# A change to a kernel

A Trainium2 kernel in raw Bass. Each change is traced through the code before it is run; then its result is given, and at the end why.

## The inputs

From the reference program:

~~~python
D_MODEL = 1024
BATCH = 1
SEQ = 256
DEPTH = 1
DEC_BATCH = 1
DEC_SEQ = 64
PAST_LEN = 256
CHUNK = 64
Q_BLOCK = 128
A_HEADS = 8
A_DH = 64
A_DV = 2 * A_DH
B_HEADS = 16
B_DH = 64
ROPE_THETA = 500000.0
ROPE_DIMS = A_DH // 4
N_GROUPS = 4
EXP_PER_GROUP = 8
N_EXPERTS = N_GROUPS * EXP_PER_GROUP
TOP_K = 2
D_EXPERT = 256
EPS = 1e-6
NEG_INF = -1e30
A_QW = 2 * A_HEADS * A_DH
A_KW = 2 * A_HEADS * A_DH
A_VW = A_HEADS * A_DV
B_W = B_HEADS * B_DH
IN_COLS = A_QW + A_KW + A_VW + 3 * B_W + 2 * D_MODEL
kernel_name = 'hybrid_diffattn_stickbreak_hmoe_stream_step'
_drawn_inputs = setup_inputs
def setup_inputs(seed: int = 0) -> dict:
    key = jax.random.key(seed)
    ks = jax.random.split(key, 32)
    f32 = jnp.float32
    def nrm(k, shape, scale):
        return jax.random.normal(k, shape, dtype=f32) * scale
    D = D_MODEL
    return {
        'x_prompt': nrm(ks[0], (BATCH, SEQ, D), 1.0),
        'x_sample': nrm(ks[1], (DEC_BATCH, DEC_SEQ, D), 1.0),
        'cache_a_k': nrm(ks[2], (DEPTH, DEC_BATCH, PAST_LEN, 2 * A_HEADS, A_DH), 1.0),
        'cache_a_v': nrm(ks[3], (DEPTH, DEC_BATCH, PAST_LEN, A_HEADS, A_DV), 1.0),
        'cache_b_k': nrm(ks[4], (DEPTH, DEC_BATCH, PAST_LEN, B_HEADS, B_DH), 1.0),
        'cache_b_v': nrm(ks[5], (DEPTH, DEC_BATCH, PAST_LEN, B_HEADS, B_DH), 1.0),
        'c_prompt': nrm(ks[6], (BATCH, D), 1.0),
        'c_sample': nrm(ks[7], (DEC_BATCH, D), 1.0),
        'norm1_g': 1.0 + nrm(ks[8], (DEPTH, D), 0.02),
        'norm2_g': 1.0 + nrm(ks[9], (DEPTH, D), 0.02),
        'w_ada': nrm(ks[10], (DEPTH, D, 6 * D), 0.5 * D ** -0.5),
        'b_ada': nrm(ks[11], (DEPTH, 6 * D), 0.02),
        'w_in': nrm(ks[12], (DEPTH, D, IN_COLS), D ** -0.5),
        'a_qnorm_g': 1.0 + nrm(ks[13], (DEPTH, A_DH), 0.02),
        'a_knorm_g': 1.0 + nrm(ks[14], (DEPTH, A_DH), 0.02),
        'a_lam_q1': nrm(ks[15], (DEPTH, A_DH), 0.1),
        'a_lam_k1': nrm(ks[16], (DEPTH, A_DH), 0.1),
        'a_lam_q2': nrm(ks[17], (DEPTH, A_DH), 0.1),
        'a_lam_k2': nrm(ks[18], (DEPTH, A_DH), 0.1),
        'a_subln_g': 1.0 + nrm(ks[19], (DEPTH, A_DV), 0.02),
        'w_oa': nrm(ks[20], (DEPTH, A_VW, D), A_VW ** -0.5),
        'w_ob': nrm(ks[21], (DEPTH, B_W, D), B_W ** -0.5),
        'w_out': nrm(ks[22], (DEPTH, D, D), D ** -0.5),
        'w_rg': nrm(ks[23], (DEPTH, D, N_GROUPS), D ** -0.5),
        'b_rg': nrm(ks[24], (DEPTH, N_GROUPS), 0.01),
        'w_re': nrm(ks[25], (DEPTH, D, N_EXPERTS), D ** -0.5),
        'b_re': nrm(ks[26], (DEPTH, N_EXPERTS), 0.01),
        'w1': nrm(ks[27], (DEPTH, N_EXPERTS, D, D_EXPERT), D ** -0.5),
        'w3': nrm(ks[28], (DEPTH, N_EXPERTS, D, D_EXPERT), D ** -0.5),
        'w2': nrm(ks[29], (DEPTH, N_EXPERTS, D_EXPERT, D), D_EXPERT ** -0.5),
    }
def setup_inputs(seed=0):
    import zlib
    import numpy as np
    out = dict(_drawn_inputs(seed))
    spreads = {}
    factors = {'cache_b_k': 7.11,
     'cache_b_v': 3.284,
     'norm1_g': 3.039,
     'norm2_g': 6.121,
     'a_qnorm_g': 8.0,
     'a_knorm_g': 2.926,
     'a_lam_q1': 7.977,
     'a_lam_k1': 8.0,
     'a_lam_q2': 8.0,
     'a_lam_k2': 8.0,
     'a_subln_g': 8.0,
     'b_rg': 8.0,
     'b_re': 8.0,
     'cache_a_k': 8.0,
     'cache_a_v': 8.0}
    for name, (base, spread) in spreads.items():
        noise = np.random.default_rng([zlib.crc32(name.encode()), seed]).standard_normal(out[name].shape)
        drawn = base * np.exp(spread * noise) if base else spread * noise
        out[name] = __import__('jax').numpy.asarray(drawn.astype(out[name].dtype))
    for name, factor in factors.items():
        out[name] = (out[name] * factor).astype(out[name].dtype)
    return out
~~~

## The kernel

This version passes the check below. Parts that the changes do not touch are left out, as marked.

~~~python
from contextlib import ExitStack
import numpy as np
import concourse.bass as bass
from concourse import mybir
P = 128
D = 1024
KD = D // P
SEQ, DEC, PAST = 256, 64, 256
TOK = SEQ + DEC
TILES = 3
PADDED = TILES * P
A_HEADS, B_PAIRS = 8, 8
GROUPS, PER_GROUP = 4, 8
EXPERTS = GROUPS * PER_GROUP
FE = 256
SLOTS = 64
MAX_ROUNDS = TOK // SLOTS
EPS = 1e-6
NEG = -1e30
LAM_INIT = 0.2
ADA_COLS = 256
UNIT = 3 * P
MIX_COLS = 256
ALU = mybir.AluOpType
ACT = mybir.ActivationFunctionType
AX = mybir.AxisListType.X
# ... lines 27 to 30 left out
C_ID, C_TRI, C_LT, C_ROPEC, C_ROPES = 0, 128, 256, 384, 432
C_TOK, C_THR, C_W4, C_W8, C_E = 480, 483, 488, 492, 500
C_ALL = 532
# ... lines 34 to 52 left out
def rows_of(t):
    return P if t < 2 else DEC
def build(nc, t_in, t_out):
    g = t_in
    ctx = ExitStack()
    with ctx:
        def sem(name):
            return ctx.enter_context(nc.semaphore(name))
        top = nc.sbuf_base
        end = top + nc.sbuf_bytes_remaining
        def place(name, shape, dt, at):
            assert at + 4 * int(np.prod(shape[1:])) <= end, name
            return nc.alloc_sbuf_tensor_at(name, shape, dt, offset=at)
        cursor = [(top + 31) // 32 * 32]
        def take(name, shape, dt=F32):
            at = cursor[0]
            cursor[0] += (4 * int(np.prod(shape[1:])) + 31) // 32 * 32
            return place(name, shape, dt, at)
# ... lines 71 to 73 left out
        before = cst[:, C_LT:C_LT + P]
# ... lines 75 to 157 left out
        cursor[0] = hT_at
        h2tok = take("h2tok", [P, TILES, D])
        xn2 = place("xn2", [P, TILES, D], F32, cursor[0])
        ya = take("ya", [P, TILES, D])
        yb = h2tok
        xg = [take(f"xg{j}", [SLOTS, D]) for j in range(2)]
        xgT = [take(f"xgT{j}", [P, KD, SLOTS]) for j in range(2)]
# ... lines 165 to 190 left out
        M = take("M", [P, TILES, EXPERTS])
# ... lines 192 to 199 left out
        tab = take("tab", [SLOTS, EXPERTS, 3])
        tab_i = take("tab_i", [SLOTS, EXPERTS, 2], U32)
        idx = [take(f"idx{j}", [SLOTS, 1], U32) for j in range(2)]
        row_idx = [take(f"row_idx{j}", [SLOTS, 1], U32) for j in range(2)]
        assert cursor[0] <= end, (cursor[0], end)
        ps = ctx.enter_context(nc.psum_tensor("ps", [P, 8, 512], F32))
        h2_dram = nc.dram_tensor("h2_rows", [PADDED, D], F32).ap()
        tab_dram = nc.dram_tensor("slot_table", [MAX_ROUNDS * SLOTS * EXPERTS, 3], F32).ap()
        y_dram = nc.dram_tensor("expert_rows", [1 + 2 * TOK, D], F32).ap()
        small_in = sem("small_in"); rows_in = sem("rows_in"); x_in = sem("x_in"); router_in = sem("router_in")
        setup_done = sem("setup_done"); zero_ready = sem("zero_ready")
        c_act = sem("c_act"); c_dve = sem("c_dve"); vecT_done = sem("vecT_done"); vec_ready = sem("vec_ready")
        raw_loaded = [sem(f"raw_loaded{j}") for j in range(2)]
# ... lines 213 to 229 left out
        a_oT = sem("a_oT"); a_ohi = sem("a_ohi"); a_olo = sem("a_olo")
        b_cache = [sem(f"b_cache{j}") for j in range(2)]
        b_q = sem("b_q"); b_k = sem("b_k"); b_vp = sem("b_vp")
        b_q_out = sem("b_q_out"); b_k_out = sem("b_k_out"); b_v_out = sem("b_v_out")
        b_tk = sem("b_tk"); b_tk_out = sem("b_tk_out"); b_tc = sem("b_tc"); b_tc_out = sem("b_tc_out")
        b_stored = [sem(f"b_stored{j}") for j in range(2)]
        b_z = sem("b_z"); b_zero = sem("b_zero"); b_l = sem("b_l"); b_sp = sem("b_sp"); b_spm = sem("b_spm")
        b_c = sem("b_c"); b_w = sem("b_w"); b_wm = sem("b_wm"); b_o = sem("b_o"); b_ohi = sem("b_ohi"); b_olo = sem("b_olo")
        x_g = sem("x_g"); x_o = sem("x_o"); x_e = sem("x_e"); x_sig = sem("x_sig"); x_mix = sem("x_mix")
        m_hi = sem("m_hi"); m_ready = sem("m_ready")
        gb_done = sem("gb_done"); gb_ready = sem("gb_ready")
        o_done = sem("o_done"); o_added = sem("o_added")
        h2_ready = sem("h2_ready"); r_T = sem("r_T"); r_rows = sem("r_rows"); h2_stored = sem("h2_stored")
        r_log = sem("r_log"); r_sub = sem("r_sub"); r_exp = sem("r_exp"); r_e2 = sem("r_e2"); r_e2x = sem("r_e2x")
        r_M = sem("r_M"); r_rank = sem("r_rank"); r_pos = sem("r_pos"); rounds_ready = sem("rounds_ready")
        tab_zero = sem("tab_zero"); tab_put = sem("tab_put"); tab_in = sem("tab_in"); tab_ready = sem("tab_ready")
        ew_loaded = [sem(f"ew_loaded{q}") for q in range(4)]
        ew_used = [sem(f"ew_used{q}") for q in range(4)]
        idx_set = sem("idx_set")
        gathered = [sem(f"gathered{j}") for j in range(2)]
        e_T = [sem(f"e_T{j}") for j in range(2)]
        e_xT = [sem(f"e_xT{j}") for j in range(2)]
        e_h = [sem(f"e_h{j}") for j in range(2)]
        e_exp = [sem(f"e_exp{j}") for j in range(2)]
        e_hid = [sem(f"e_hid{j}") for j in range(2)]
        e_y = [sem(f"e_y{j}") for j in range(2)]
        e_out_a = [sem(f"e_out_a{j}") for j in range(2)]
        e_out_v = [sem(f"e_out_v{j}") for j in range(2)]
        y_stored = [sem(f"y_stored{j}") for j in range(2)]
        back = sem("back"); y_done = sem("y_done"); stored = sem("stored")
        S_A, S_MIXA, S_B, S_MIXB, S_OUT = 0, 8, 16, 24, 32
# ... lines 261 to 263 left out
        def f32(ap):
            return ap.bitcast(F32)
        block = ctx.enter_context(nc.Block())
        @block.sync
        def _(sp):
# ... lines 269 to 274 left out
            def load_ada(c, j, wait):
                for s, v in wait:
                    sp.wait_ge(s, v)
                sp.dma_start(raw[j][:, :, 0:ADA_COLS], w_ada3[:, :, bass.ds(c * ADA_COLS, ADA_COLS)]).then_inc(raw_loaded[j], 48)
            load_ada(0, 0, [])
            load_ada(1, 1, [])
            sp.dma_start(x_sb[:, 0:2, :], g["x_prompt"][0].rearrange("(t p) d -> p t d", p=P)).then_inc(x_in, 16)
            sp.dma_start(x_sb[0:DEC, 2, :], g["x_sample"][0]).then_inc(x_in, 16)
            for n, name in enumerate(("a_lam_q1", "a_lam_k1", "a_lam_q2", "a_lam_k2")):
                sp.dma_start(lam_rows[:, n, :], g[name].partition_broadcast(P)).then_inc(rows_in, 16)
            for n in range(4):
# ... lines 286 to 295 left out
            def load_unit(base, h, j):
                for n in range(3):
                    sp.dma_start(raw[j][:, :, n * P:(n + 1) * P],
                                 w_in3[:, :, bass.ds(base + n * D + h * P, P)]).then_inc(raw_loaded[j], 16)
            def load_prj(j, src, c):
                sp.dma_start(raw[j][:, :, 0:MIX_COLS], src[:, :, bass.ds(c * MIX_COLS, MIX_COLS)]).then_inc(raw_loaded[j], 48)
            def cache(kc, vc, ks, vs, h, s):
                sp.dma_start(kc[:], ks.rearrange("(t p) n -> p t n", p=P)[:, :, bass.ds(h * P, P)]).then_inc(s, 16)
                sp.dma_start(vc[:], vs.rearrange("(t p) n -> p t n", p=P)[:, :, bass.ds(h * P, P)]).then_inc(s, 16)
            def store(src_k, src_v, outs, h, s):
                kp, vp, kss, vss = outs
                for dst, src in ((kp, src_k), (vp, src_v)):
                    sp.dma_start(dst.rearrange("(t p) n -> p t n", p=P)[:, :, bass.ds(h * P, P)], src[:, 0:2, :]).then_inc(s, 16)
                for dst, src in ((kss, src_k), (vss, src_v)):
                    sp.dma_start(dst[:, bass.ds(h * P, P)], src[0:DEC, 2, :]).then_inc(s, 16)
            def a_cache_load(h, j, first):
                if not first:
                    sp.wait_ge(a_qkT, h - 1)
                    sp.wait_ge(a_pv, h - 1)
                cache(a_kc[j], a_vc[j], g["cache_a_k"], g["cache_a_v"], h, a_cache[j])
            def a_weights(h, j):
                sp.wait_ge(split_done, S_A + h + 1)
                load_unit(0, h + 2, j)
            def a_store(h, j):
                sp.wait_ge(a_roped, h + 1)
                store(stage[j][:, :, P:2 * P], stage[j][:, :, 2 * P:3 * P],
                      [t_out[n] for n in ("a_k_prompt", "a_v_prompt", "a_k_sample", "a_v_sample")], h, a_stored[j])
# ... lines 323 to 343 left out
            def mix_loads(gate_col, prj, s0, c):
                for j in range(2):
                    units = sp.to_reg(s0 + 2 * c - 1 + j)
                    sp.wait_ge(small_in, 16)
                    sp.wait_ge(split_done, units)
                    load_prj(j, prj if j else w_in3[:, :, gate_col:gate_col + D], c)
# ... lines 350 to 367 left out
            def b_store(p, j):
                sp.wait_ge(b_tk_out, p + 1)
                sp.wait_ge(b_v_out, p + 1)
                store(b_ktok[j][:], b_v[j][:],
                      [t_out[n] for n in ("b_k_prompt", "b_v_prompt", "b_k_sample", "b_v_sample")], p, b_stored[j])
# ... lines 373 to 396 left out
            def load_expert(q, e):
                w1s, w3s, w2s = ew[q]
                sp.dma_start(w1s[:], g["w1"].rearrange("e (p k) f -> e p k f", k=KD)[e]).then_inc(ew_loaded[q], 16)
                sp.dma_start(w3s[:], g["w3"].rearrange("e (p k) f -> e p k f", k=KD)[e]).then_inc(ew_loaded[q], 16)
                sp.dma_start(w2s[:], g["w2"].rearrange("e (p m) d -> e p m d", m=2)[e]).then_inc(ew_loaded[q], 16)
            sp.wait_ge(split_done, S_OUT + 4)
            sp.wait_ge(unit_used, S_OUT + 4)
            sp.wait_ge(o_added, 12)
            count = sp.alloc_register("sp_rounds")
            sp.reg_mov(count, 1)
            with sp.Fori(0, count) as r:
                with sp.Fori(0, 8) as i:
                    for q in range(4):
                        sp.wait_ge(ew_used[q], 8 * r + i)
                        load_expert(q, 4 * i + q)
                sp.wait_ge(rounds_ready, 1)
                sp.reg_load(count, rnd_i[0:1, 0:1])
            sp.wait_ge(y_done, 2)
            sp.dma_start(t_out["y_prompt"].rearrange("(t p) d -> p t d", p=P), x_sb[:, 0:2, :]).then_inc(stored, 16)
            sp.dma_start(t_out["y_sample"], x_sb[0:DEC, 2, :]).then_inc(stored, 16)
            sp.wait_ge(stored, 32)
            for s in a_stored + b_stored:
                sp.wait_ge(s, 4 * 64)
        @block.tensor
        def _(pe):
            def bank(b):
                return ps[:, b, :]
            def mm3(out, lhs_hi, lhs_lo, rhs_hi, rhs_lo, first, last):
                nc.tensor.matmul(out, lhs_hi, rhs_hi, start=first, stop=False, skip_group_check=True)
                nc.tensor.matmul(out, lhs_hi, rhs_lo, start=False, stop=False, skip_group_check=True)
                return nc.tensor.matmul(out, lhs_lo, rhs_hi, start=False, stop=last, skip_group_check=True)
            def mm(out, lhs, rhs, first, last=True):
                return nc.tensor.matmul(out, lhs, rhs, start=first, stop=last, skip_group_check=True)
            pe.wait_ge(c_dve, 1)
            nc.tensor.transpose(ps[:, 0, 0:80], vec_rows[:], ident[0:80, 0:80]).then_inc(vecT_done, 1)
            pe.wait_ge(vec_ready, 1)
            def ada(c, j, value):
                pe.wait_ge(raw_loaded[j], value)
                for m in range(2):
                    for k in range(KD):
                        last = mm(ps[:, 7, bass.ds((2 * c + m) * 2, 2)], raw[j][:, k, m * P:(m + 1) * P],
                                  vec_cols[:, 64 + k:80:KD], k == 0, k == KD - 1)
                last.then_inc(ada_used, 1)
            with pe.Fori(0, 4) as i:
                for j in range(2):
                    ada(2 * i + j, j, 48 * (i + 1))
            def rows_to_columns(src, k, b):
                for t in range(TILES):
                    last = nc.tensor.transpose(ps[:, b, t * P:(t + 1) * P], src[:, t, k * P:(k + 1) * P], ident)
                return last
# ... lines 447 to 452 left out
            def proj_tile(h, j, t, first):
# ... lines 454 to 457 left out
                for k in range(KD):
                    sl = slice(t * P, (t + 1) * P)
                    last = mm3(ps[:, t, 0:UNIT], hT_hi[:, k, sl], hT_lo[:, k, sl], w_hi[j][:, k, :], w_lo[j][:, k, :],
                               k == 0, k == KD - 1)
                last.then_inc(a_proj, 1)
                if t == 2:
                    pe.drain()
                    pe.nop().then_inc(unit_used, 1)
            def a_iteration(h, j, P_on, qk_on, s1_on, o_on, cache_value):
                jq = 1 - j
                if P_on:
                    proj_tile(h, j, 0, isinstance(h, int) and h == 0)
                if o_on:
# ... lines 471 to 476 left out
                    for t, pairs in ((0, ((0, v[:, 0, :]),)), (1, ((1, v[:, 0, :]), (2, v[:, 1, :]))),
                                     (2, ((3, vc[:, 0, :]), (4, vc[:, 1, :]), (5, v[:, 2, :])))):
                        for n, (blk, rhs) in enumerate(pairs):
                            last = mm(ps[:, 7, t * P:(t + 1) * P], aT[:, blk * P:(blk + 1) * P], rhs,
                                      n == 0, n == len(pairs) - 1)
                    last.then_inc(a_pv, 1)
                if s1_on:
                    pe.wait_ge(a_exp[0], h - 1)
                    for mp in range(2):
                        r = slice(64 * mp, 64 * mp + 64)
                        last = mm(ps[:, 5 + mp, 0:320], qkT[r, 256:384], qkT[r, 640:960], True)
                    last.then_inc(a_s[1], 1)
# ... lines 489 to 496 left out
                if qk_on:
# ... lines 498 to 500 left out
                    st = stage[jq]
                    for n, src in enumerate((st[:, 0, 0:P], st[:, 1, 0:P], st[:, 2, 0:P], st[:, 0, P:2 * P])):
                        nc.tensor.transpose(ps[:, 3, n * P:(n + 1) * P], src, ident)
                    if o_on:
                        pe.wait_ge(a_olo, h - 2)
                    for n, src in enumerate((st[:, 1, P:2 * P], a_kc[jq][:, 0, :], a_kc[jq][:, 1, :], st[:, 2, P:2 * P])):
                        last = nc.tensor.transpose(ps[:, 4, n * P:(n + 1) * P], src, ident)
                    last.then_inc(a_qkT, 1)
# ... lines 509 to 521 left out
                if qk_on:
# ... lines 523 to 526 left out
                    for mp in range(2):
                        r = slice(64 * mp, 64 * mp + 64)
                        mm(ps[:, 5 + mp, 0:128], qkT[r, 0:128], qkT[r, 384:512], True)
                        last = mm(ps[:, 5 + mp, 128:384], qkT[r, 128:256], qkT[r, 384:640], False)
# ... lines 531 to 538 left out
            def mix(c, s0, first):
                for j, (rhs_hi, rhs_lo, done) in enumerate(((hT_hi, hT_lo, x_g), (oT_hi, oT_lo, x_o))):
# ... lines 541 to 549 left out
                    pe.drain()
                    pe.nop().then_inc(unit_used, 1)
            first_mix = [0]
            pe.wait_ge(a_staged, 24)
# ... lines 554 to 557 left out
            def b_iteration(p, j, P_on, z_on, w_on, first, cache_value):
# ... lines 559 to 614 left out
                if P_on:
                    pe.wait_ge(b_q_out, p + 1)
                    for t in range(TILES):
                        sl = slice(t * P, (t + 1) * P)
                        for k in range(KD):
                            last = mm3(ps[:, 0, sl], hT_hi[:, k, sl], hT_lo[:, k, sl],
                                       w_hi[j][:, k, 2 * P:3 * P], w_lo[j][:, k, 2 * P:3 * P], k == 0, k == KD - 1)
                    last.then_inc(b_vp, 1)
                    pe.drain()
                    pe.nop().then_inc(unit_used, 1)
                if z_on:
                    pe.wait_ge(b_spm, p)
# ... lines 627 to 664 left out
            pe.wait_ge(x_mix, 16)
            for n, col in enumerate((16, 40)):
                for s in range(2):
                    if n:
# ... lines 669 to 674 left out
            for u in range(4):
                pe.wait_ge(split_done, S_OUT + u + 1)
                for t in range(TILES):
                    if u == 1 or u == 2 or u == 3:
                        pe.wait_ge(o_added, 3 * (u - 1) + t + 1)
                    for k in range(KD):
                        sl = slice(t * P, min((t + 1) * P, TOK))
                        last = mm3(ps[0:rows_of(t), t, 0:MIX_COLS], oT_hi[:, k, sl], oT_lo[:, k, sl],
                                   w_hi[u % 2][:, k, 0:MIX_COLS], w_lo[u % 2][:, k, 0:MIX_COLS], k == 0, k == KD - 1)
                    last.then_inc(o_done, 1)
                pe.drain()
                pe.nop().then_inc(unit_used, 1)
            pe.wait_ge(n_scaled, 6)
            pe.wait_ge(gb_ready, 4)
# ... lines 689 to 691 left out
            rows_to_columns(xn2, KD - 1, 0).then_inc(n_T, 1)
            pe.wait_ge(h2_ready, 1)
            pe.wait_ge(router_in, 64)
            for t in range(TILES):
# ... lines 696 to 699 left out
            for t in range(TILES):
                for half in range(2):
                    b = 2 + 2 * t + half if t < 2 else 6 + half
                    for k in range(4):
                        last = nc.tensor.transpose(ps[:, b, k * P:(k + 1) * P], xnT[:, 4 * half + k, t * P:(t + 1) * P], ident)
                    last.then_inc(r_T, 1)
            pe.wait_ge(r_M, 1)
            for t in range(TILES):
                for u in range(t):
                    mm(ps[:, 0, t * EXPERTS:(t + 1) * EXPERTS], ones[:], M[:, u, :], u == 0, False)
                mm(ps[:, 0, t * EXPERTS:(t + 1) * EXPERTS], before, M[:, t, :], t == 0)
            for t in range(TILES):
                last = mm(ps[:, 0, 3 * EXPERTS:4 * EXPERTS], ones[:], M[:, t, :], t == 0, t == 2)
            last.then_inc(r_rank, 1)
            pe.wait_ge(rounds_ready, 1)
            pe.wait_ge(r_rows, 6)
            rounds = pe.value_load(rnd_i[0:1, 0:1], min_val=1, max_val=MAX_ROUNDS)
            def gather_T(q, n2):
                j = q % 2
                rows, copied = pe.to_reg(16 * (n2 + 1)), pe.to_reg(n2)
                pe.wait_ge(rounds_ready, 1)
                pe.wait_ge(gathered[j], rows)
                pe.wait_ge(e_xT[j], copied)
                for k in range(KD):
                    last = nc.tensor.transpose(ps[:, j, k * SLOTS:(k + 1) * SLOTS], xg[j][:, k:D:KD], ident[0:SLOTS, 0:SLOTS])
                last.then_inc(e_T[j], 1)
            def hidden(q, n4, n2):
                j = q % 2
                pe.wait_ge(ew_loaded[q], 48 * (n4 + 1))
                pe.wait_ge(e_xT[j], n2 + 1)
                pe.wait_ge(e_hid[j], n2)
                for w in range(2):
                    for m in range(2):
                        for k in range(KD):
                            c = (2 * w + m) * SLOTS
                            last = mm(ps[:, 2 + j, c:c + SLOTS], ew[q][w][:, k, m:FE:2], xgT[j][:, k, :], k == 0, k == KD - 1)
                last.then_inc(e_h[j], 1)
            def down(q, n4, n2):
                j = q % 2
                pe.wait_ge(e_hid[j], n2 + 1)
                pe.wait_ge(e_out_a[j], n2)
                pe.wait_ge(e_out_v[j], n2)
                for half in range(2):
                    for m in range(2):
                        last = mm(ps[0:SLOTS, 4 + 2 * j + half, :], hid[j][:, m, :], ew[q][2][:, m, half * 512:(half + 1) * 512],
                                  m == 0, m == 1)
                last.then_inc(e_y[j], 1)
                pe.drain()
                pe.nop().then_inc(ew_used[q], 1)
            with pe.Fori(0, rounds) as r:
                with pe.Fori(0, 8) as i:
                    n4 = 8 * r + i
                    n2 = 2 * n4
                    gather_T(0, n2)
# ... lines 754 to 765 left out
        def _(act):
            A = nc.scalar.activation
# ... lines 768 to 770 left out
            def root(dst, tmp, src, n, done):
                A(tmp, src, ACT.Ln, bias=eps[:, 0:1], scale=1.0 / n)
                act.drain()
                A(dst, tmp, ACT.Exp, scale=-0.5).then_inc(done, 1)
            def norm_rows(scratch):
                for t in range(TILES):
                    A(scratch[:, t, :], x_sb[:, t, :], ACT.Square, accum_out=stat[:, t:t + 1])
                act.drain()
                root(rstd[:], stat_ln[:], stat[:], D, n_rstd)
            def norm_out(n0):
                for k in range(0, KD, 2):
                    act.wait_ge(n_T, n0 + k + 1)
                    A(xnT[:, k, :], ps[:, k, 0:PADDED], ACT.Copy).then_inc(n_out_a, 1)
            act.wait_ge(setup_done, 1)
            act.wait_ge(x_in, 32)
            norm_rows(xn)
# ... lines 787 to 789 left out
            def split(s, j, loaded):
                act.wait_ge(raw_loaded[j], loaded)
                if not (isinstance(s, int) and s < 2):
                    act.wait_ge(unit_used, s - 1)
                A(w_hi[j][:], raw[j][:], ACT.Copy).then_inc(split_hi, 1)
# ... lines 795 to 797 left out
            def a_iteration(h, j, P_on, qk_on, s1_on, o_on, loaded, store_value):
# ... lines 799 to 810 left out
                def stage_out(t):
                    act.wait_ge(a_proj, 3 * h + t + 1)
                    if t == 0:
                        if store_value is not None:
                            act.wait_ge(a_stored[j], store_value)
                            act.wait_ge(a_qkT, h - 1)
                            act.wait_ge(a_vkept, h - 1)
                    A(stage[j][:, t, :], ps[:, t, 0:UNIT], ACT.Copy).then_inc(a_staged, 1)
# ... lines 819 to 833 left out
                if o_on:
                    act.wait_ge(a_oT, h - 2)
                    A(oT_hi[:, bass.ds(h - 3, 1), :].rearrange("p a n -> p (a n)"), ps[:, 4, 0:TOK], ACT.Copy,
                      scale=subln[:, 0:1]).then_inc(a_ohi, 1)
                if qk_on:
# ... lines 839 to 845 left out
                if qk_on:
                    act.wait_ge(a_max[0], h)
                    for mp in range(2):
                        for t, sl in ((0, slice(0, 128)), (1, slice(128, 384))):
                            last = A(probs[mp][:, sl], ps[:, 5 + mp, sl], ACT.Exp, bias=a_nmx[:, mp, t:t + 1],
                                     accum_out=a_sum[:, mp, t:t + 1])
# ... lines 852 to 859 left out
            def mix(c, s0, n0, next_loaded, first):
                for m in range(2):
                    act.wait_ge(x_g, n0 + c + 1)
                    if not first:
                        act.wait_ge(x_mix, 2 * n0 + 2 * c - 1 + m)
                    A(sig[m][:], ps[:, m, 0:TOK], ACT.Exp, scale=-1.0).then_inc(x_e, 1)
                if next_loaded is not None:
                    for j in range(2):
                        split(s0 + 2 * c + 2 + j, j, next_loaded)
# ... lines 869 to 874 left out
            def b_iteration(p, j, P_on, z_on, w_on, loaded):
# ... lines 876 to 884 left out
                if w_on:
                    act.wait_ge(b_o, p - 1)
                    A(oT_hi[:, bass.ds(p - 2, 1), :].rearrange("p a n -> p (a n)"), ps[:, 3, 0:TOK], ACT.Copy).then_inc(b_ohi, 1)
                if loaded is not None:
                    split(S_B + p + 1, 1 - j, loaded)
# ... lines 890 to 931 left out
            split(S_OUT + 3, 1, 48 * 30)
            act.wait_ge(o_added, 12)
            norm_rows(xn2)
            norm_out(8)
            act.wait_ge(r_sub, 1)
            A(lsub[:], lsub[:], ACT.Exp).then_inc(r_exp, 1)
            for t in range(TILES):
                act.wait_ge(r_T, 2 * t + 1)
                A(h2tok[:, t, 0:512], ps[:, 2 + 2 * t, :], ACT.Copy).then_inc(r_rows, 1)
            act.wait_ge(r_e2, 1)
            A(e2[:], e2[:], ACT.Exp).then_inc(r_e2x, 1)
            act.wait_ge(rounds_ready, 1)
            rounds = act.value_load(rnd_i[0:1, 0:1], min_val=1, max_val=MAX_ROUNDS)
            def columns_out(q, n2):
                j = q % 2
                act.wait_ge(e_T[j], n2 + 1)
                act.wait_ge(e_h[j], n2)
                A(xgT[j][:], ps[:, j, :].rearrange("p (k s) -> p k s", k=KD), ACT.Copy).then_inc(e_xT[j], 1)
            def expo(q, n2):
                j = q % 2
                act.wait_ge(e_h[j], n2 + 1)
                act.wait_ge(e_hid[j], n2)
                A(h_e[j][:], ps[:, 2 + j, 0:2 * SLOTS], ACT.Exp, scale=-1.0).then_inc(e_exp[j], 1)
            def rows_out(q, n2, r, e):
                j = q % 2
                act.wait_ge(e_y[j], n2 + 1)
                act.wait_ge(y_stored[j], 16 * n2)
                A(y_sb[j][:, 0:512], ps[0:SLOTS, 4 + 2 * j, :], ACT.Copy,
                  scale=tab[:, bass.ds(e, 1), 2:3].rearrange("p a b -> p (a b)")).then_inc(e_out_a[j], 1)
            with act.Fori(0, rounds) as r:
                act.wait_ge(tab_in, 16 * r + 16)
                with act.Fori(0, 8) as i:
                    n2 = 16 * r + 2 * i
                    columns_out(0, n2)
                    columns_out(1, n2)
                    expo(0, n2)
                    columns_out(2, n2 + 1)
                    expo(1, n2)
                    rows_out(0, n2, r, 4 * i)
# ... lines 971 to 977 left out
        def _(dve):
            V = nc.vector
# ... lines 980 to 995 left out
            def scale_rows(dst, n0):
                dve.wait_ge(n_rstd, n0)
                for t in range(TILES):
                    V.tensor_scalar(dst[:, t, :], x_sb[:, t, :], rstd[:, t:t + 1], None, ALU.mult).then_inc(n_scaled, 1)
            def norm_out(n0):
                for k in range(1, KD, 2):
                    dve.wait_ge(n_T, n0 + k + 1)
                    V.tensor_copy(xnT[:, k, :], ps[:, 0 if k == KD - 1 else k, 0:PADDED]).then_inc(n_out_v, 1)
            def modulate(gain, shift, n0):
                dve.wait_ge(n_out_a, n0)
                dve.wait_ge(n_out_v, n0)
                for k in range(KD):
                    for s, sl in ((0, slice(0, SEQ)), (1, slice(SEQ, TOK))):
                        last = V.tensor_scalar(xnT[:, k, sl], xnT[:, k, sl], gain[:, k, s:s + 1],
                                               mod[:, shift + k, s:s + 1], ALU.mult, ALU.add)
                return last
            def mod_columns(lo, hi, gain, scale_at, norm_at):
                n = hi - lo
                V.tensor_tensor(mod[:, lo:hi, :], ps[:, 7, 2 * lo:2 * hi].rearrange("p (n s) -> p n s", s=2),
                                vec_cols[:, lo:hi].unsqueeze(2).broadcast_to([P, n, 2]), ALU.add)
                dve.drain()
                V.scalar_tensor_tensor(gain[:], mod[:, scale_at:scale_at + KD, :], 1.0,
                                       vec_cols[:, norm_at:norm_at + KD].unsqueeze(2).broadcast_to([P, KD, 2]),
                                       ALU.add, ALU.mult).then_inc(mod_ready, 1)
                dve.drain()
# ... lines 1021 to 1031 left out
            def split(s, j):
                dve.wait_ge(split_hi, s + 1)
                V.tensor_tensor(w_lo[j][:], raw[j][:], f32(w_hi[j][:]), ALU.subtract).then_inc(split_done, 1)
            split(0, 0)
            def combine(parts, f):
                V.reciprocal(a_rec[:, :, parts[0][0]:parts[-1][0] + 1], a_sum[:, :, parts[0][0]:parts[-1][0] + 1])
                dve.drain()
                V.tensor_scalar(a_rec[:, 1, parts[0][0]:parts[-1][0] + 1], a_rec[:, 1, parts[0][0]:parts[-1][0] + 1],
                                neg_lam[:, 0:1], None, ALU.mult)
                for t, sl in parts:
                    V.tensor_scalar(amap[:, sl], probs[0][:, sl], a_rec[:, 0, t:t + 1], None, ALU.mult)
                dve.drain()
                for t, sl in parts:
                    last = V.scalar_tensor_tensor(amap[:, sl], probs[1][:, sl], a_rec[:, 1, t:t + 1], amap[:, sl],
                                                  ALU.mult, ALU.add)
                last.then_inc(a_comb, 1)
            def a_iteration(h, j, qk_on, s1_on, o_on, split_on):
# ... lines 1049 to 1085 left out
                if qk_on:
# ... lines 1087 to 1094 left out
                    combine([(0, slice(0, 128)), (1, slice(128, 384))], 0)
            dve.wait_ge(setup_done, 1)
            for h in range(4):
                a_iteration(h, h % 2, h >= 1, h >= 2, h >= 3, True)
# ... lines 1099 to 1172 left out
            for u in range(4):
                for t in range(TILES):
                    n, r = 3 * u + t, rows_of(t)
                    dve.wait_ge(o_done, n + 1)
                    dve.wait_ge(gb_ready, 2)
                    sl = slice(u * MIX_COLS, (u + 1) * MIX_COLS)
                    V.tensor_tensor(wtmp[0:r, t, :], ps[0:r, t, 0:MIX_COLS], g1b[0:r, t // 2, sl], ALU.mult)
                    dve.drain()
# ... lines 1181 to 1185 left out
            norm_out(8)
            modulate(gain2, 24, 8).then_inc(h2_ready, 1)
            def bc(a, n):
                return a.unsqueeze(len(a.shape)).broadcast_to(list(a.shape) + [n])
            def row(a, n):
                return cst[:, a:a + n].unsqueeze(1).broadcast_to([P, TILES, n])
            def tt(out, a, b, op):
                ins = V.tensor_tensor(out, a, b, op)
                dve.drain()
                return ins
            def red(out, a, op):
                ins = V.tensor_reduce(out, a, AX, op)
                dve.drain()
                return ins
# ... lines 1200 to 1222 left out
            V.tensor_tensor(e2[:], m2[:], m1[:], ALU.subtract).then_inc(r_e2, 1)
            for n, eh in enumerate((eh1, eh2)):
                dst = E1[n][:].rearrange("p t (g e) -> p t g e", g=GROUPS)
                V.tensor_tensor(dst, bc(g1h[:], 8), eh[:].unsqueeze(2).broadcast_to([P, TILES, GROUPS, 8]), ALU.mult)
# ... lines 1227 to 1229 left out
            for t in range(TILES):
                dve.wait_ge(r_T, 2 * t + 2)
                V.tensor_copy(h2tok[:, t, 512:1024], ps[:, 3 + 2 * t, :]).then_inc(r_rows, 1)
            dve.wait_ge(r_exp, 1)
            red(pgsum[:], lsub[:], ALU.add)
# ... lines 1235 to 1249 left out
            V.tensor_reduce(cnt[:], ps[:, 0, 96:128], AX, ALU.max)
            dve.drain()
            for n in range(2):
                tt(rtmp[:], E1[n][:], rank[:], ALU.mult)
                red(posf[:, n, :], rtmp[:], ALU.add)
            V.tensor_copy(posi[:], posf[:]).then_inc(r_pos, 1)
            V.tensor_scalar(thr[:], cst[:, C_THR:C_THR + MAX_ROUNDS], cnt[:, 0:1], None, ALU.is_lt)
            dve.drain()
            red(rnd[:], thr[:], ALU.add)
            V.tensor_copy(rnd_i[:], rnd[:])
            dve.drain()
            dve.nop().then_inc(rounds_ready, 1)
            rounds = dve.value_load(rnd_i[0:1, 0:1], min_val=1, max_val=MAX_ROUNDS)
            def swiglu(q, n2):
                j = q % 2
                dve.wait_ge(e_exp[j], n2 + 1)
                V.tensor_scalar(h_s[j][:], h_e[j][:], 1.0, None, ALU.add)
                dve.drain()
                V.reciprocal(h_s[j][:], h_s[j][:])
                dve.drain()
                V.tensor_tensor(h_s[j][:], h_s[j][:], ps[:, 2 + j, 0:2 * SLOTS], ALU.mult)
                dve.drain()
                dve.wait_ge(e_y[j], n2)
                V.tensor_tensor(hid[j][:].rearrange("p m s -> p (m s)"), h_s[j][:], ps[:, 2 + j, 2 * SLOTS:4 * SLOTS],
                                ALU.mult).then_inc(e_hid[j], 1)
            def rows_out(q, n2, e):
                j = q % 2
                dve.wait_ge(e_y[j], n2 + 1)
                dve.wait_ge(y_stored[j], 16 * n2)
                V.tensor_scalar(y_sb[j][:, 512:1024], ps[0:SLOTS, 5 + 2 * j, :],
                                tab[:, bass.ds(e, 1), 2:3].rearrange("p a b -> p (a b)"), None, ALU.mult).then_inc(e_out_v[j], 1)
            with dve.Fori(0, rounds) as r:
                dve.wait_ge(tab_in, 16 * r + 16)
                V.tensor_copy(tab_i[:], tab[:, :, 0:2]).then_inc(tab_ready, 1)
                with dve.Fori(0, 8) as i:
                    n2 = 16 * r + 2 * i
                    swiglu(0, n2)
                    swiglu(1, n2)
                    rows_out(0, n2, 4 * i)
                    swiglu(2, n2 + 1)
                    rows_out(1, n2, 4 * i + 1)
# ... lines 1291 to 1305 left out
            dve.drain()
            dve.nop().then_inc(y_done, 2)
        @block.gpsimd
        def _(pool):
            G = nc.gpsimd
# ... lines 1311 to 1318 left out
            pool.drain()
            pool.nop().then_inc(setup_done, 1)
            def rope(m, j, v_free):
                pool.wait_ge(a_scaled, m + 1)
# ... lines 1323 to 1329 left out
                def over_heads(a, lo, hi):
                    return a[:, :, lo:hi].unsqueeze(2).broadcast_to([P, TILES, 4, hi - lo])
# ... lines 1332 to 1336 left out
                if v_free is not None:
                    before = pool.to_reg(v_free)
                    pool.wait_ge(setup_done, 1)
                    pool.wait_ge(a_pv, before)
                G.tensor_copy(v_keep[j][:], st[:, :, 256:384]).then_inc(a_vkept, 1)
# ... lines 1342 to 1351 left out
            pool.drain()
            pool.nop().then_inc(b_zero, 1)
            def causal(bufs, done):
                for hh in range(2):
                    blocks = bufs[0][:, hh, :].rearrange("p (u c) -> p u c", c=P)[:, 0:3:2, :]
                    G.affine_select(out=blocks, in_=blocks, pattern=[[0, 2], [1, P]], compare_op=ALU.is_gt, fill=0.0,
                                    base=0, channel_multiplier=-1)
                blocks = bufs[1][:, :, P:P + DEC]
                G.affine_select(out=blocks, in_=blocks, pattern=[[0, 2], [1, DEC]], compare_op=ALU.is_gt, fill=0.0,
                                base=0, channel_multiplier=-1).then_inc(done, 1)
            pool.wait_ge(b_sp, 1)
            causal(z_sp, b_spm)
            with pool.Fori(1, 8) as m:
                pool.wait_ge(setup_done, 1)
                pool.wait_ge(b_w, m)
                causal(z_w, b_wm)
                logits = pool.to_reg(m + 1)
                pool.wait_ge(setup_done, 1)
                pool.wait_ge(b_sp, logits)
                causal(z_sp, b_spm)
            pool.wait_ge(b_w, 8)
            causal(z_w, b_wm)
            pool.wait_ge(r_rows, 6)
            pool.dma_start(h2_dram.rearrange("(t p) d -> p t d", p=P), h2tok[:]).then_inc(h2_stored, 16)
            pool.wait_ge(r_pos, 1)
            pool.wait_ge(tab_zero, 16)
            for n in range(2):
                for t in range(TILES):
                    r = rows_of(t)
                    G.indirect_dma_start(tab_dram, bass.IndirectOffsetOnAxis(ap=posi[0:r, n, t:t + 1], axis=0),
                                         pair[n][0:r, t, :], None).then_inc(tab_put, 16)
            pool.wait_ge(tab_put, 96)
            pool.wait_ge(h2_stored, 16)
            pool.wait_ge(rounds_ready, 1)
            rounds = pool.value_load(rnd_i[0:1, 0:1], min_val=1, max_val=MAX_ROUNDS)
            def gather(q, n2, e):
                j = q % 2
                read = pool.to_reg(n2)
                pool.wait_ge(setup_done, 1)
                pool.wait_ge(e_T[j], read)
                G.tensor_copy(idx[j][:], tab_i[:, bass.ds(e, 1), 0:1].rearrange("p a b -> p (a b)"))
                pool.drain()
                G.indirect_dma_start(xg[j][:], None, h2_dram, bass.IndirectOffsetOnAxis(ap=idx[j][:, 0:1], axis=0)).then_inc(gathered[j], 16)
            def scatter(q, n2, e):
                j = q % 2
                halves = pool.to_reg(n2 + 1)
                pool.wait_ge(setup_done, 1)
                pool.wait_ge(e_out_a[j], halves)
                pool.wait_ge(e_out_v[j], halves)
                G.tensor_copy(row_idx[j][:], tab_i[:, bass.ds(e, 1), 1:2].rearrange("p a b -> p (a b)"))
                pool.drain()
                G.indirect_dma_start(y_dram, bass.IndirectOffsetOnAxis(ap=row_idx[j][:, 0:1], axis=0), y_sb[j][:], None).then_inc(y_stored[j], 16)
            def experts(n2, e, first):
                gather(0, n2, e)
                gather(1, n2, e + 1)
                if not first:
                    scatter(2, n2 - 1, e - 2)
                    scatter(3, n2 - 1, e - 1)
                gather(2, n2 + 1, e + 2)
                gather(3, n2 + 1, e + 3)
                scatter(0, n2, e)
                scatter(1, n2, e + 1)
            with pool.Fori(0, rounds) as r:
                for j in range(2):
                    pool.wait_ge(y_stored[j], 256 * r)
                pool.dma_start(tab[:], tab_dram.rearrange("(s e) a -> s e a", e=EXPERTS)[bass.ds(r * SLOTS, SLOTS)]).then_inc(tab_in, 16)
                after = pool.to_reg(r + 1)
                pool.wait_ge(setup_done, 1)
                pool.wait_ge(tab_ready, after)
                experts(16 * r, 0, True)
                with pool.Fori(1, 8) as i:
                    experts(16 * r + 2 * i, 4 * i, False)
                scatter(2, 16 * r + 15, 30)
                scatter(3, 16 * r + 15, 31)
            stored_rows = pool.to_reg(256 * rounds)
            pool.wait_ge(setup_done, 1)
            for j in range(2):
                pool.wait_ge(y_stored[j], stored_rows)
            for n, dst in enumerate((ya, yb)):
                first = 1 + n * TOK
                pool.dma_start(dst[:, 0:2, :], y_dram[first:first + SEQ].rearrange("(t p) d -> p t d", p=P)).then_inc(back, 16)
                pool.dma_start(dst[0:DEC, 2, :], y_dram[first + SEQ:first + TOK]).then_inc(back, 16)
_SHAPES = (("y_prompt", (1, SEQ, D)), ("y_sample", (1, DEC, D)),
           ("a_k_prompt", (1, 1, SEQ, 16, 64)), ("a_v_prompt", (1, 1, SEQ, 8, 128)),
           ("b_k_prompt", (1, 1, SEQ, 16, 64)), ("b_v_prompt", (1, 1, SEQ, 16, 64)),
           ("a_k_sample", (1, 1, DEC, 16, 64)), ("a_v_sample", (1, 1, DEC, 8, 128)),
           ("b_k_sample", (1, 1, DEC, 16, 64)), ("b_v_sample", (1, 1, DEC, 16, 64)))
def kernel(**inputs):
# ... lines 1440 to 1450 left out
    t_in = {name: nc.dram_tensor("in_" + name, a.shape, mybir.dt.from_np(a.dtype), kind="ExternalInput").ap()
            for name, a in arrays.items()}
    t_out = {name: nc.dram_tensor("out_" + name, (shape[-3] * shape[-2] * shape[-1] // D, D) if len(shape) == 5 else shape[1:],
# ... lines 1454 to 1458 left out
~~~

## The check

Each version is built for the chip and then run in the instruction-level simulator with its race detector on. The run must end, and the outputs must be finite and agree with the reference within bounds. A version can fail by a data race, a semaphore race, a deadlock, NaN or inf, wrong values, a read of memory that it has not written, or a refusal by the build. The simulator fills memory that was never written with NaN and refuses most reads of bytes that still belong to an earlier tile.

## Change 1, to the kernel above

~~~diff
--- before.py
+++ after.py
@@ -239,10 +239,11 @@
         m_hi = sem("m_hi"); m_ready = sem("m_ready")
         gb_done = sem("gb_done"); gb_ready = sem("gb_ready")
         o_done = sem("o_done"); o_added = sem("o_added")
-        h2_ready = sem("h2_ready"); r_T = sem("r_T"); r_rows = sem("r_rows"); h2_stored = sem("h2_stored")
+        h2_ready = sem("h2_ready"); r_T = sem("r_T"); r_rows = sem("r_rows");
         r_log = sem("r_log"); r_sub = sem("r_sub"); r_exp = sem("r_exp"); r_e2 = sem("r_e2"); r_e2x = sem("r_e2x")
         r_M = sem("r_M"); r_rank = sem("r_rank"); r_pos = sem("r_pos"); rounds_ready = sem("rounds_ready")
         tab_zero = sem("tab_zero"); tab_put = sem("tab_put"); tab_in = sem("tab_in"); tab_ready = sem("tab_ready")
+        idx_ready = [sem(f"idx_ready{j}") for j in range(2)]; row_ready = [sem(f"row_ready{j}") for j in range(2)]
         ew_loaded = [sem(f"ew_loaded{q}") for q in range(4)]
         ew_used = [sem(f"ew_used{q}") for q in range(4)]
         idx_set = sem("idx_set")
@@ -407,7 +408,7 @@
             with sp.Fori(0, count) as r:
                 with sp.Fori(0, 8) as i:
                     for q in range(4):
-                        sp.wait_ge(ew_used[q], 8 * r + i)
+                        sp.wait_ge(ew_used[q], 8 * r + i + 1)
                         load_expert(q, 4 * i + q)
                 sp.wait_ge(rounds_ready, 1)
                 sp.reg_load(count, rnd_i[0:1, 0:1])
@@ -427,6 +428,8 @@
                 return nc.tensor.matmul(out, lhs_lo, rhs_hi, start=False, stop=last, skip_group_check=True)
             def mm(out, lhs, rhs, first, last=True):
                 return nc.tensor.matmul(out, lhs, rhs, start=first, stop=last, skip_group_check=True)
+            for s in e_T + e_h + e_y + ew_used:
+                pe.nop().then_inc(s, 1)
             pe.wait_ge(c_dve, 1)
             nc.tensor.transpose(ps[:, 0, 0:80], vec_rows[:], ident[0:80, 0:80]).then_inc(vecT_done, 1)
             pe.wait_ge(vec_ready, 1)
@@ -716,7 +719,7 @@
             rounds = pe.value_load(rnd_i[0:1, 0:1], min_val=1, max_val=MAX_ROUNDS)
             def gather_T(q, n2):
                 j = q % 2
-                rows, copied = pe.to_reg(16 * (n2 + 1)), pe.to_reg(n2)
+                rows, copied = pe.to_reg(16 * (n2 + 1)), pe.to_reg(n2 + 1)
                 pe.wait_ge(rounds_ready, 1)
                 pe.wait_ge(gathered[j], rows)
                 pe.wait_ge(e_xT[j], copied)
@@ -726,8 +729,8 @@
             def hidden(q, n4, n2):
                 j = q % 2
                 pe.wait_ge(ew_loaded[q], 48 * (n4 + 1))
-                pe.wait_ge(e_xT[j], n2 + 1)
-                pe.wait_ge(e_hid[j], n2)
+                pe.wait_ge(e_xT[j], n2 + 2)
+                pe.wait_ge(e_hid[j], n2 + 1)
                 for w in range(2):
                     for m in range(2):
                         for k in range(KD):
@@ -736,9 +739,9 @@
                 last.then_inc(e_h[j], 1)
             def down(q, n4, n2):
                 j = q % 2
-                pe.wait_ge(e_hid[j], n2 + 1)
-                pe.wait_ge(e_out_a[j], n2)
-                pe.wait_ge(e_out_v[j], n2)
+                pe.wait_ge(e_hid[j], n2 + 2)
+                pe.wait_ge(e_out_a[j], n2 + 1)
+                pe.wait_ge(e_out_v[j], n2 + 1)
                 for half in range(2):
                     for m in range(2):
                         last = mm(ps[0:SLOTS, 4 + 2 * j + half, :], hid[j][:, m, :], ew[q][2][:, m, half * 512:(half + 1) * 512],
@@ -941,21 +944,23 @@
             act.wait_ge(r_e2, 1)
             A(e2[:], e2[:], ACT.Exp).then_inc(r_e2x, 1)
             act.wait_ge(rounds_ready, 1)
+            for s in e_xT + e_out_a:
+                act.nop().then_inc(s, 1)
             rounds = act.value_load(rnd_i[0:1, 0:1], min_val=1, max_val=MAX_ROUNDS)
             def columns_out(q, n2):
                 j = q % 2
-                act.wait_ge(e_T[j], n2 + 1)
-                act.wait_ge(e_h[j], n2)
+                act.wait_ge(e_T[j], n2 + 2)
+                act.wait_ge(e_h[j], n2 + 1)
                 A(xgT[j][:], ps[:, j, :].rearrange("p (k s) -> p k s", k=KD), ACT.Copy).then_inc(e_xT[j], 1)
             def expo(q, n2):
                 j = q % 2
-                act.wait_ge(e_h[j], n2 + 1)
-                act.wait_ge(e_hid[j], n2)
+                act.wait_ge(e_h[j], n2 + 2)
+                act.wait_ge(e_hid[j], n2 + 1)
                 A(h_e[j][:], ps[:, 2 + j, 0:2 * SLOTS], ACT.Exp, scale=-1.0).then_inc(e_exp[j], 1)
             def rows_out(q, n2, r, e):
                 j = q % 2
-                act.wait_ge(e_y[j], n2 + 1)
-                act.wait_ge(y_stored[j], 16 * n2)
+                act.wait_ge(e_y[j], n2 + 2)
+                act.wait_ge(y_stored[j], 16 * n2 + 16)
                 A(y_sb[j][:, 0:512], ps[0:SLOTS, 4 + 2 * j, :], ACT.Copy,
                   scale=tab[:, bass.ds(e, 1), 2:3].rearrange("p a b -> p (a b)")).then_inc(e_out_a[j], 1)
             with act.Fori(0, rounds) as r:
@@ -1259,6 +1264,8 @@
             V.tensor_copy(rnd_i[:], rnd[:])
             dve.drain()
             dve.nop().then_inc(rounds_ready, 1)
+            for s in e_hid + e_out_v:
+                dve.nop().then_inc(s, 1)
             rounds = dve.value_load(rnd_i[0:1, 0:1], min_val=1, max_val=MAX_ROUNDS)
             def swiglu(q, n2):
                 j = q % 2
@@ -1269,13 +1276,13 @@
                 dve.drain()
                 V.tensor_tensor(h_s[j][:], h_s[j][:], ps[:, 2 + j, 0:2 * SLOTS], ALU.mult)
                 dve.drain()
-                dve.wait_ge(e_y[j], n2)
+                dve.wait_ge(e_y[j], n2 + 1)
                 V.tensor_tensor(hid[j][:].rearrange("p m s -> p (m s)"), h_s[j][:], ps[:, 2 + j, 2 * SLOTS:4 * SLOTS],
                                 ALU.mult).then_inc(e_hid[j], 1)
             def rows_out(q, n2, e):
                 j = q % 2
-                dve.wait_ge(e_y[j], n2 + 1)
-                dve.wait_ge(y_stored[j], 16 * n2)
+                dve.wait_ge(e_y[j], n2 + 2)
+                dve.wait_ge(y_stored[j], 16 * n2 + 16)
                 V.tensor_scalar(y_sb[j][:, 512:1024], ps[0:SLOTS, 5 + 2 * j, :],
                                 tab[:, bass.ds(e, 1), 2:3].rearrange("p a b -> p (a b)"), None, ALU.mult).then_inc(e_out_v[j], 1)
             with dve.Fori(0, rounds) as r:
@@ -1372,7 +1379,8 @@
             pool.wait_ge(b_w, 8)
             causal(z_w, b_wm)
             pool.wait_ge(r_rows, 6)
-            pool.dma_start(h2_dram.rearrange("(t p) d -> p t d", p=P), h2tok[:]).then_inc(h2_stored, 16)
+            for j, ts in enumerate((slice(0, 2), slice(2, 3))):
+                pool.dma_start(h2_dram.rearrange("(t p) d -> p t d", p=P)[:, ts, :], h2tok[:, ts, :]).then_inc(y_stored[j], 16)
             pool.wait_ge(r_pos, 1)
             pool.wait_ge(tab_zero, 16)
             for n in range(2):
@@ -1381,25 +1389,30 @@
                     G.indirect_dma_start(tab_dram, bass.IndirectOffsetOnAxis(ap=posi[0:r, n, t:t + 1], axis=0),
                                          pair[n][0:r, t, :], None).then_inc(tab_put, 16)
             pool.wait_ge(tab_put, 96)
-            pool.wait_ge(h2_stored, 16)
+            for j in range(2):
+                pool.wait_ge(y_stored[j], 16)
             pool.wait_ge(rounds_ready, 1)
             rounds = pool.value_load(rnd_i[0:1, 0:1], min_val=1, max_val=MAX_ROUNDS)
             def gather(q, n2, e):
                 j = q % 2
-                read = pool.to_reg(n2)
+                copied = pool.to_reg(n2 + 1)
                 pool.wait_ge(setup_done, 1)
-                pool.wait_ge(e_T[j], read)
-                G.tensor_copy(idx[j][:], tab_i[:, bass.ds(e, 1), 0:1].rearrange("p a b -> p (a b)"))
-                pool.drain()
+                pool.wait_ge(e_T[j], copied)
+                G.tensor_copy(idx[j][:], tab_i[:, bass.ds(e, 1), 0:1].rearrange("p a b -> p (a b)")).then_inc(idx_ready[j], 1)
+                pool.wait_ge(setup_done, 1)
+                pool.wait_ge(idx_ready[j], copied)
                 G.indirect_dma_start(xg[j][:], None, h2_dram, bass.IndirectOffsetOnAxis(ap=idx[j][:, 0:1], axis=0)).then_inc(gathered[j], 16)
             def scatter(q, n2, e):
                 j = q % 2
-                halves = pool.to_reg(n2 + 1)
+                halves, copied = pool.to_reg(n2 + 2), pool.to_reg(n2 + 1)
+                before_this = pool.to_reg(16 * (n2 + j) + 16)
                 pool.wait_ge(setup_done, 1)
                 pool.wait_ge(e_out_a[j], halves)
                 pool.wait_ge(e_out_v[j], halves)
-                G.tensor_copy(row_idx[j][:], tab_i[:, bass.ds(e, 1), 1:2].rearrange("p a b -> p (a b)"))
-                pool.drain()
+                G.tensor_copy(row_idx[j][:], tab_i[:, bass.ds(e, 1), 1:2].rearrange("p a b -> p (a b)")).then_inc(row_ready[j], 1)
+                pool.wait_ge(setup_done, 1)
+                pool.wait_ge(row_ready[j], copied)
+                pool.wait_ge(y_stored[1 - j], before_this)
                 G.indirect_dma_start(y_dram, bass.IndirectOffsetOnAxis(ap=row_idx[j][:, 0:1], axis=0), y_sb[j][:], None).then_inc(y_stored[j], 16)
             def experts(n2, e, first):
                 gather(0, n2, e)
@@ -1413,7 +1426,7 @@
                 scatter(1, n2, e + 1)
             with pool.Fori(0, rounds) as r:
                 for j in range(2):
-                    pool.wait_ge(y_stored[j], 256 * r)
+                    pool.wait_ge(y_stored[j], 256 * r + 16)
                 pool.dma_start(tab[:], tab_dram.rearrange("(s e) a -> s e a", e=EXPERTS)[bass.ds(r * SLOTS, SLOTS)]).then_inc(tab_in, 16)
                 after = pool.to_reg(r + 1)
                 pool.wait_ge(setup_done, 1)
@@ -1423,7 +1436,7 @@
                     experts(16 * r + 2 * i, 4 * i, False)
                 scatter(2, 16 * r + 15, 30)
                 scatter(3, 16 * r + 15, 31)
-            stored_rows = pool.to_reg(256 * rounds)
+            stored_rows = pool.to_reg(256 * rounds + 16)
             pool.wait_ge(setup_done, 1)
             for j in range(2):
                 pool.wait_ge(y_stored[j], stored_rows)
~~~

### Trace

1. The hunks, in order.
 - Semaphores: `h2_stored` goes; `idx_ready[0..1]` and `row_ready[0..1]` come.
 - SP: the wait on `ew_used[q]` goes from `8 * r + i` to `8 * r + i + 1`.
 - PE: nops at its start add 1 to `e_T`, `e_h`, `e_y`, `ew_used`. `gather_T`, `hidden` and `down` wait one higher on `e_xT`, `e_hid`, `e_out_a`, `e_out_v`.
 - ACT: nops add 1 to `e_xT`, `e_out_a`. Waits on `e_T`, `e_h`, `e_hid`, `e_y` are one higher, and on `y_stored` 16 higher.
 - DVE: nops add 1 to `e_hid`, `e_out_v`. Waits on `e_y` and `y_stored` are shifted likewise.
 - Pool: the `h2_dram` store becomes two DMAs counted on `y_stored[0]` and `y_stored[1]`. `gather` and `scatter` replace a drain by a semaphore wait. `scatter` also waits on the other `y_stored`. The round and final waits are 16 higher.

2. Is every new semaphore declared before use, and is none dropped but used? `idx_ready` and `row_ready` are lists of two, indexed by `j`. The printed uses of `h2_stored` were the store and its wait, and both are replaced. Net growth is three semaphores. The full list is partly left out, so an exact total cannot be formed.

3. Expert weights. The prime makes `ew_used[q]` = 1. Round 0: i=0 waits 1, met at once; i=1 waits 2, which needs one `down`; i=7 waits 8, which needs seven. Round 1, i=0 waits 9: eight downs plus the prime. Each load of `ew[q]` therefore follows the previous matmuls from it, whose completion is covered by `pe.drain()` before the incrementing nop. The first load is held by `split_done`, `unit_used` and `o_added`, so the early prime opens nothing.

4. Could a prime on a nop be mistaken for completion of work? A nop's increment does not signal completion of earlier engine instructions, as the Trainium skill's PSUM page warns. Each prime replaces a wait for zero in trip 0, so it was never standing for earlier work. Bank reuse is still held on PE by `pe.wait_ge(r_rows, 6)` and `rounds_ready` before the loop.

5. Transposes, n2=0, q=0. `gather_T` waits `gathered[0]` >= 16 and `e_xT[0]` >= 1; the ACT prime gives 1 after `rounds_ready`, and needs nothing from the PE loop. `e_T[0]` becomes 2. `columns_out` waits `e_T` >= 2 and `e_h` >= 1, both met, and makes `e_xT` 2. At n2=1, `gather_T` waits `e_xT` >= 2, which is the first copy out of the bank. At n2=15 it waits 16: prime plus fifteen. Correct.

6. Hidden and down. `hidden(0)` waits `e_xT` >= 2, the real copy, and `e_hid` >= 1, the DVE prime; `e_h` becomes 2. `expo` waits `e_h` >= 2 and `e_hid` >= 1. `e_exp` has no prime, and `swiglu` still waits `e_exp` >= n2+1 = 1: consistent. It waits `e_y` >= 1, then makes `e_hid` 2. `down` waits `e_hid` >= 2 and both `e_out` >= 1, then makes `e_y` 2. `rows_out` on ACT and DVE waits 2. At n2=8 these are 10, 9, 10, 9 and 10, each the old value plus the prime. No wait is left unshifted in the printed functions. The calls in the omitted loop parts pass indices to these same functions.

7. `y_stored` as a shared counter. `h2tok[:, 0:2]` adds 16 to `y_stored[0]` and tile 2 adds 16 to `y_stored[1]`; together they cover all three tiles, and `r_rows` >= 6 precedes them. Could the 16 units be mixed with a scatter's? Pool waits both for 16 before the loop, so no scatter is in flight with the store. `rows_out` at n2=0 waits 16; at n2=1 it waits 32, store plus first scatter. Two scatters on one j cannot overlap: the second needs `e_out_a` >= n2+2, and that `rows_out` waited for the first scatter's full count. Partial engine increments therefore cannot satisfy a wait early.

8. Does the gather read a complete `h2_dram`? Both 16-waits precede the loop. The descriptor split changes no address.

9. `gather`. Counter `idx_ready[j]` starts at 0; at n2=0 the copy makes 1 and the wait is for 1. At n2=1 `e_T[j]` >= 2 needs the first transpose, which waited for `gathered[j]` 16, so the earlier DMA has finished with `idx[j]` and `xg[j]`. Then `idx_ready` is 2 and the wait is 2. In round 1, n2=16, `idx_ready` reaches 17 and the wait is 17. Pool copy completion is attached to the copy itself, so `wait_ge(idx_ready[j], copied)` orders all eight cores' writes before the DMA issue.

10. `scatter`. `halves` = n2+2 is the prime plus n2+1 half-writes. `row_ready` counts from 0 and is waited at n2+1, as in step 9. The old reader of `row_idx[j]` finished through the `y_stored` wait in `rows_out`.

11. Can the cross wait deadlock? Order is q=0,1,2,3. scatter(0, 0): waits `y_stored[1]` >= 16, only the store. scatter(1, 0): j=1, waits `y_stored[0]` >= 32, the store plus scatter 0, already issued. scatter(2, 1): waits `y_stored[1]` >= 32, scatter 1 issued. scatter(3, 1): waits `y_stored[0]` >= 48, two issued. In the loop at i=1, n2=2, scatter(2, n2-1=1) and scatter(3, 1) take these same numbers, then scatter(0, 2) waits `y_stored[1]` >= 48: prime and two. Last, scatter(3, 15): waits `y_stored[0]` >= 272, sixteen scatters and the store. Every target is already issued, so no cycle. The wait also orders scatters that may share a row of `y_dram`.

12. Round boundary. Sixteen scatters per j give 256; round r waits `256 * r + 16`, exactly the issued total. All reads of `tab_i` by Pool have completed by the `idx_ready` and `row_ready` waits, and the `e_out` chain covers `tab` readers, before `tab` is reloaded. The final wait is `256 * rounds + 16`, so `h2tok`, aliased as `yb`, is overwritten only after its store and all scatters.

13. Registers. Each `scatter` makes three registers instead of one across eight call sites, 16 more on Pool. Whether they are recycled, and the limit, are not stated by the Trainium skill; this is the residual risk.

14. The riskiest new access is the DMA reading `idx[j]` and `row_idx[j]` without the drain, closed by `pool.wait_ge(idx_ready[j], copied)` and `pool.wait_ge(row_ready[j], copied)`. All offsets balance. The forecast is a pass, with register pressure or an unseen use of `h2_stored` as the remaining doubt.

Verdict before the run: it passes the check (chance of passing: 85 in 100).

### Result

The version passed the check.

## Why change 1 passed

A near version failed with a data race:

~~~text
RaceCondition: Single-core race (core 0)
WRITE(expert_rows) without proper synchronization with prior op WRITE(expert_rows) that updates y_stored0 to 16, but this WRITE only waited on y_stored0 >= 0. Both are SDMA packets (numbered per (queue, engine) ring, over the whole run, in the order their producers registered them): prior is packets on SWDGE queue 0 (qPoolDynamic) engines 0,1,2,3,4,5,6,7,8,9,10,11,12,13,14,15 (#12 on engine 0); current is packets on SWDGE queue 0 (qPoolDynamic) engines 0,1,2,3,4,5,6,7,8,9,10,11,12,13,14,15 (#13 on engine 0): the two DMAs spray these bytes over their engines differently (or the simulator does n [cut]
[cut]
~~~

From that version to this one (the hunks that bear on the fault; 13 others are left out):

~~~diff
--- before.py
+++ after.py
@@ -1397,5 +1405,6 @@
             def scatter(q, n2, e):
                 j = q % 2
-                halves = pool.to_reg(n2 + 1)
+                halves, copied = pool.to_reg(n2 + 2), pool.to_reg(n2 + 1)
+                before_this = pool.to_reg(16 * (n2 + j) + 16)
                 pool.wait_ge(setup_done, 1)
                 pool.wait_ge(e_out_a[j], halves)
@@ -1403,5 +1412,6 @@
                 G.tensor_copy(row_idx[j][:], tab_i[:, bass.ds(e, 1), 1:2].rearrange("p a b -> p (a b)")).then_inc(row_ready[j], 1)
                 pool.wait_ge(setup_done, 1)
-                pool.wait_ge(row_ready[j], halves)
+                pool.wait_ge(row_ready[j], copied)
+                pool.wait_ge(y_stored[1 - j], before_this)
                 G.indirect_dma_start(y_dram, bass.IndirectOffsetOnAxis(ap=row_idx[j][:, 0:1], axis=0), y_sb[j][:], None).then_inc(y_stored[j], 16)
             def experts(n2, e, first):
~~~

The easiest place to break is the pair of scatters into `y_dram`. scatter(0, 0) counts on `y_stored[0]` and scatter(1, 0) on `y_stored[1]`, so waits on the own counter alone order nothing between them. The near version had no cross wait. Its message names two writes of `expert_rows`: the prior raises `y_stored0` to 16, the current waited only for 0. That is likely scatter(0, 0) against scatter(1, 0).

Here `pool.wait_ge(y_stored[1 - j], before_this)` closes it. For scatter(1, 0) the value is 16 * (0 + 1) + 16 = 32: the store's 16 plus scatter 0's 16. scatter(2, 1) waits for 32 on `y_stored[1]`, and scatter(3, 15) for 272 on `y_stored[0]`. Each target is already issued, so no wait deadlocks, and full counts mean landed data.

The rule is the Trainium skill's (DMA page): two DMAs on one queue are not ordered, and the completion semaphore is the ordering a kernel has. The message applies it.

The first kernel had no cross wait either. What stood there was `pool.drain()` between the row index copy and the DMA; both later versions dropped it. It is likely what the checker accepted, but its reason is not printed, and a drain of the engine is not shown to wait for DMA data.

On a chip. No chip run of this version is shown, and a pass in the simulator leaves that open.

The trace in hindsight. The forecast was right. Step 11 decided it: it computed the cross-wait targets and noted that the wait orders scatters that may share a row. Its targets 16, 32, 32, 48, 48 and 272 recount correctly.

Step 14 is false in naming the "riskiest new access" as the DMA reading `idx[j]` and `row_idx[j]`. The near version already had the `row_ready` wait, at the same value n2 + 1, and failed on the writes to `expert_rows`.

Step 6 is false in "No wait is left unshifted in the printed functions": the waits on `e_exp` (n2 + 1), `ew_loaded` (48 * (n4 + 1)) and `gathered` are unshifted, rightly, as they have no prime.

Step 13's register doubt is settled by the pass for this build. Step 14's doubt about an unseen use of `h2_stored` is settled too.

To carry over. When a drain before an indirect DMA is replaced by a semaphore on the index copy, check that consecutive scatters into one DRAM tensor, counted on alternating semaphores, still wait for each other's full count.
